# A change to a kernel

A Trainium2 kernel in Tile. Each change is traced through the code before it is run; then its result is given, and at the end why.

## The inputs

From the reference program:

~~~python
D_MODEL = 1024
BATCH = 1
SEQ = 1024
DEPTH = 1
MEM_LEN = 256
HD = 64
SB_HEADS = 8
FOX_HEADS = 8
MEM_HEADS = 4
MEM_HD = 128
D_SB = SB_HEADS * HD
D_FOX = FOX_HEADS * HD
D_MEM = MEM_HEADS * MEM_HD
N_BRANCH = 3
D_FF = 4 * D_MODEL
BLOCK_Q = 128
EPS = 1e-6
NEG_INF = -1e30
SPLITS = (D_SB, D_SB, D_SB, D_FOX, D_FOX, D_FOX, FOX_HEADS, D_MEM, N_BRANCH * D_MODEL)
D_IN = sum(SPLITS)
kernel_name = "hybrid_stickbreak_fox_memory_block"
_drawn_inputs = setup_inputs
def setup_inputs(seed: int = 0) -> dict:
    key = jax.random.key(seed)
    ks = jax.random.split(key, 20)
    def w(k, shape, fan_in):
        return jax.random.normal(k, shape, jnp.float32) * fan_in ** -0.5
    def gain(k, shape):
        return 1.0 + 0.02 * jax.random.normal(k, shape, jnp.float32)
    L = DEPTH
    return {
        "x": jax.random.normal(ks[0], (BATCH, SEQ, D_MODEL), jnp.float32),
        "mem": jax.random.normal(ks[1], (BATCH, MEM_LEN, D_MODEL), jnp.float32),
        "g_mix_norm": gain(ks[2], (L, D_MODEL)),
        "g_mem_norm": gain(ks[3], (L, D_MODEL)),
        "w_in": w(ks[4], (L, D_MODEL, D_IN), D_MODEL),
        "b_forget": 3.0 + 0.5 * jax.random.normal(ks[5], (L, FOX_HEADS), jnp.float32),
        "g_fox_q": gain(ks[6], (L, HD)),
        "g_fox_k": gain(ks[7], (L, HD)),
        "g_mem_q": gain(ks[8], (L, MEM_HD)),
        "g_mem_k": gain(ks[9], (L, MEM_HD)),
        "w_mem_kv": w(ks[10], (L, D_MODEL, 2 * D_MEM), D_MODEL),
        "w_branch_sb": w(ks[11], (L, D_SB, D_MODEL), D_SB),
        "w_branch_fox": w(ks[12], (L, D_FOX, D_MODEL), D_FOX),
        "w_branch_mem": w(ks[13], (L, D_MEM, D_MODEL), D_MEM),
        "w_out": w(ks[14], (L, D_MODEL, D_MODEL), D_MODEL),
        "g_mlp_norm": gain(ks[15], (L, D_MODEL)),
        "w_ff_up": w(ks[16], (L, D_MODEL, D_FF), D_MODEL),
        "w_ff_down": w(ks[17], (L, D_FF, D_MODEL), D_FF),
    }
def setup_inputs(seed=0):
    import zlib
    import numpy as np
    out = dict(_drawn_inputs(seed))
    spreads = {}
    factors = {'g_mix_norm': 5.439,
     'g_mem_norm': 8.0,
     'g_fox_q': 8.0,
     'g_fox_k': 8.0,
     'g_mem_q': 8.0,
     'g_mem_k': 8.0,
     'g_mlp_norm': 9.261}
    for name, (base, spread) in spreads.items():
        noise = np.random.default_rng([zlib.crc32(name.encode()), seed]).standard_normal(out[name].shape)
        drawn = base * np.exp(spread * noise) if base else spread * noise
        out[name] = __import__('jax').numpy.asarray(drawn.astype(out[name].dtype))
    for name, factor in factors.items():
        out[name] = (out[name] * factor).astype(out[name].dtype)
    return out
~~~

## The kernel

This version passes the check below. Parts that the changes do not touch are left out, as marked.

~~~python
from contextlib import ExitStack
import numpy as np
import concourse.bacc as _bacc
import concourse.bass as bass
import concourse.tile as tile
from concourse import mybir
from concourse.bass_utils import run_bass_kernel_spmd as _run
from concourse.masks import make_identity
from concourse._compat import with_exitstack
F32 = mybir.dt.float32
F32R = mybir.dt.float32r
I32 = mybir.dt.int32
AF = mybir.ActivationFunctionType
ALU = mybir.AluOpType
AX = mybir.AxisListType
P = 128
S = 1024
D = 1024
KD = D // P
ST = S // P
MEM = 256
HD = 64
DFF = 4096
EPS = 1e-6
NEG = -1e30
WS = 4 * 264
C_SBQ, C_SBK, C_SBV = 0, 512, 1024
C_FXQ, C_FXK, C_FXV = 1536, 2048, 2560
C_F, C_MQ, C_G = 3072, 3080, 3592
def f32(ap):
    return ap.bitcast(F32)
# ... lines 32 to 52 left out
):
    nc = tc.nc
    uid = [0]
    def nm(s):
        uid[0] += 1
        return f"{s}{uid[0]}"
    class Pool:
        def __init__(self, name, side=None, **tags):
            self.tags = tags
            self.cm = tc.tile_pool(name=name, bufs=1, reuse_waits="tile",
                                   **({"side": side} if side else {}))
            self.p = self.cm.__enter__()
        def t(self, tag, shape, dt=F32):
            return self.p.tile(shape, dt, tag=tag, name=nm(tag), bufs=self.tags[tag])
        def close(self):
            self.cm.__exit__(None, None, None)
    C = Pool("c", st=24, st16=8, ss=4)
    dram = ctx.enter_context(tc.tile_pool(name="dram", bufs=1, space=bass.MemoryType.DRAM))
    psum = ctx.enter_context(tc.tile_pool(name="ps", bufs=1, space=bass.MemoryType.PSUM))
    PSB = {"pp": 2, "sc": 3, "tr": 2, "pv": 1}
    def bank(tag):
        return psum.tile([P, 512], F32, tag=tag, name=nm(tag), bufs=PSB[tag])
    flip = [0]
    ROT = ("pp", "sc", "sc", "pp", "sc")
    def mmbank():
        flip[0] += 1
        return bank(ROT[flip[0] % 5])
    ident = C.p.tile([P, P], F32, tag="ident", name="ident")
    make_identity(nc, ident)
    tri = C.p.tile([P, P], F32, tag="tri", name="tri")
    nc.gpsimd.memset(tri, 0.0)
    nc.gpsimd.affine_select(out=tri, in_=tri, pattern=[[-1, P]], compare_op=ALU.is_ge,
                            fill=NEG, base=0, channel_multiplier=1)
    sm = C.p.tile([P, 8], F32, tag="sm", name="sm")
    zero, one = sm[:, 0:1], sm[:, 1:2]
    nc.vector.memset(zero, 0.0)
    nc.vector.memset(one, 1.0)
    gq2, gk2, gmq, gmk, bfg = (sm[:, i:i + 1] for i in range(2, 7))
    for h in range(2):
        nc.sync.dma_start(gq2[h * HD:(h + 1) * HD], g_fq)
        nc.sync.dma_start(gk2[h * HD:(h + 1) * HD], g_fk)
    nc.sync.dma_start(gmq, g_mq)
    nc.sync.dma_start(gmk, g_mk)
    nc.sync.dma_start(bfg[:8], b_forget)
    nc.vector.tensor_scalar(gq2, gq2, HD ** -0.5, None, ALU.mult)
    nc.vector.tensor_scalar(gmq, gmq, P ** -0.5, None, ALU.mult)
    o_scr = [dram.tile([512, S], F32, name=f"o_scr{b}", tag=f"o_scr{b}") for b in range(3)]
    gate_scr = dram.tile([3 * D, S], F32, name="gate_scr", tag="gate_scr")
    fq_scr = dram.tile([8, 4, S], F32, name="fq_scr", tag="fq_scr")
    fk_scr = dram.tile([8, 4, S], F32, name="fk_scr", tag="fk_scr")
    def stat(n, dt=F32):
        return (C.t("st", [P, 2], dt) if n <= 2 else C.t("st16", [P, 16], dt))[:, :n]
    def rsqrt(ss, n, inv):
        v = stat(n)
        nc.vector.tensor_scalar(v, ss, inv, EPS, ALU.mult, ALU.add)
        y0 = stat(n, I32)
        nc.vector.tensor_scalar(y0, v.bitcast(I32), -0.5, 1597463007.0, ALU.mult, ALU.add)
        y = y0.bitcast(F32)
        for _ in range(3):
            a = stat(n)
            nc.vector.scalar_tensor_tensor(a, y, -0.5, y, ALU.mult, ALU.mult)
            nc.vector.tensor_tensor(a, a, v, ALU.mult)
            y2 = stat(n)
            nc.vector.scalar_tensor_tensor(y2, a, 1.5, y, ALU.add, ALU.mult)
            y = y2
        return y
    def load_w(pieces, kk, n, pool=None):
        pool = pool or W
        raw = W.t("raw", [P, WS])[:, :kk * n].rearrange("p (k n) -> p k n", n=n)
        for off, src in pieces:
            m = src.shape[1]
            nc.sync.dma_start(raw[:, :, off:off + m], src.rearrange("(k p) n -> p k n", p=P))
        hi = pool.t("whi", [P, WS], F32R)[:, :kk * n].rearrange("p (k n) -> p k n", n=n)
        lo = pool.t("wlo", [P, WS], F32R)[:, :kk * n].rearrange("p (k n) -> p k n", n=n)
        nc.scalar.activation(hi, raw, AF.Copy)
        nc.vector.tensor_tensor(lo, raw, f32(hi), ALU.subtract)
        return hi, lo
    def mm3(ps, pairs):
        n = len(pairs)
        for i, ((lh, ll), (rh, rl)) in enumerate(pairs):
            nc.tensor.matmul(ps, lh, rh, start=(i == 0), stop=False)
            nc.tensor.matmul(ps, lh, rl, start=False, stop=False)
            nc.tensor.matmul(ps, ll, rh, start=False, stop=(i == n - 1))
    def normed_T(xt, gb, hi, lo, c0, scratch):
        ss = stat(1)
        xs = scratch()
        nc.scalar.activation(xs, xt, AF.Square, accum_out=ss)
        r = rsqrt(ss, 1, 1.0 / D)
        nc.vector.scalar_tensor_tensor(xs, xt, r, gb, ALU.mult, ALU.mult)
        for k4 in range(2):
            tr = bank("tr")
            for j in range(4):
                k = 4 * k4 + j
                nc.tensor.transpose(tr[:, j * P:(j + 1) * P], xs[:, k * P:(k + 1) * P], ident)
            tr4 = tr.rearrange("p (k s) -> p k s", s=P)
            h_ = hi[:, 4 * k4:4 * k4 + 4, c0:c0 + P]
            nc.scalar.activation(h_, tr4, AF.Copy)
            nc.vector.tensor_tensor(lo[:, 4 * k4:4 * k4 + 4, c0:c0 + P], tr4, f32(h_), ALU.subtract)
    def g_broadcast(pool, tag, g):
        gb = pool.t(tag, [P, D])
        nc.sync.dma_start(gb, g.partition_broadcast(P))
        return gb
    H = Pool("h", side="right", hi=1, lo=1)
    W = Pool("w", raw=2, whi=3, wlo=3)
    A = Pool("a", v=2, pth=3, ptl=2, e=3, r=2, o=3)
    N = Pool("n0", gb=2, xt=3, xs=3)
    hTh = H.t("hi", [P, KD, S], F32R)
    hTl = H.t("lo", [P, KD, S], F32R)
    vt = A.t("v", [P, 4096], F32R)
    mhh = vt[:, :2048].rearrange("p (k s) -> p k s", k=KD)
    mhl = vt[:, 2048:].rearrange("p (k s) -> p k s", k=KD)
    gb = g_broadcast(N, "gb", g_memn)
    for m in range(2):
        mt = N.t("xt", [P, D])
        nc.sync.dma_start(mt, mem[m * P:(m + 1) * P, :])
        normed_T(mt, gb, mhh, mhl, m * P, lambda: N.t("xs", [P, D]))
    gb = g_broadcast(N, "gb", g_mix)
    for s in range(ST):
        xt = N.t("xt", [P, D])
        nc.sync.dma_start(xt, x[s * P:(s + 1) * P, :])
        normed_T(xt, gb, hTh, hTl, s * P, lambda: N.t("xs", [P, D]))
    N.close()
    B = Pool("b", q=4, q2=4, k1=6, k2=6)
    vt = A.t("v", [P, 4096], F32R)
    mkh = vt[:, 0:1024].rearrange("p (h m) -> p h m", h=4)
    mkl = vt[:, 1024:2048].rearrange("p (h m) -> p h m", h=4)
    mvh = vt[:, 2048:3072].rearrange("p (j e) -> p j e", j=2)
    mvl = vt[:, 3072:4096].rearrange("p (j e) -> p j e", j=2)
    def head_stats(ps, ss, hd):
        sq = A.t("o", [P, 512])[:, :256]
        nc.scalar.activation(sq, ps, AF.Square)
        nc.vector.tensor_reduce(ss, sq.rearrange("p (h d) -> p h d", d=hd), AX.X, ALU.add)
    def natural(w2, hh, hl, s, n=256):
        ps = bank("pp")[:, :n]
        mm3(ps, [((hh[:, k, s * P:(s + 1) * P], hl[:, k, s * P:(s + 1) * P]),
                  (w2[k // 4][0][:, k % 4, :], w2[k // 4][1][:, k % 4, :])) for k in range(KD)])
        return ps
    def halves(w, cols):
        res = []
        for h in range(2):
            rows = slice(h * 512, (h + 1) * 512)
            pieces, off = [], 0
            for c0, n in cols:
                pieces.append((off, w[rows, c0:c0 + n]))
                off += n
            res.append(load_w(pieces, 4, off))
        return res
    for c in range(2):
        w2 = halves(w_kv, [(c * 256, 256)])
        raw = A.t("e", [P, D])[:, :512].rearrange("p (m d) -> p m d", m=2)
        ss = stat(4)
        for m in range(2):
            ps = natural(w2, mhh, mhl, m)
            nc.vector.tensor_copy(raw[:, m, :], ps)
            head_stats(ps, ss[:, 2 * m:2 * m + 2], P)
        r = rsqrt(ss, 4, 1.0 / P)
        raw4 = raw.rearrange("p m (h d) -> p (m h) d", h=2)
        nc.vector.tensor_tensor(raw4, raw4, r.unsqueeze(2).to_broadcast([P, 4, P]), ALU.mult)
        tr = bank("tr")
        for h in range(2):
            for m in range(2):
                nc.tensor.transpose(tr[:, (2 * h + m) * P:(2 * h + m + 1) * P],
                                    raw[:, m, h * P:(h + 1) * P], ident)
        dh = vt[:, 512 * c:512 * c + 512]
        dl = vt[:, 1024 + 512 * c:1024 + 512 * c + 512]
        nc.scalar.activation(dh, tr, AF.Copy, scale=gmk)
        nc.vector.scalar_tensor_tensor(dl, tr, gmk, f32(dh), ALU.mult, ALU.subtract)
    for c in range(2):
        w2 = halves(w_kv, [(512 + c * 256, 256)])
        for m in range(2):
            ps = natural(w2, mhh, mhl, m)
            dh = mvh[:, m, c * 256:(c + 1) * 256]
            nc.scalar.activation(dh, ps, AF.Copy)
            nc.vector.tensor_tensor(mvl[:, m, c * 256:(c + 1) * 256], ps, f32(dh), ALU.subtract)
    def mem_attention(h, half, qh, ql):
        pt_ = A.t("e", [P, D])
        pr = pt_.rearrange("p (t m) -> p t m", m=MEM)
        l = stat(4)
        for t2 in range(2):
            sc = bank("sc")
            for j in range(2):
                t = 2 * t2 + j
                mm3(sc[:, j * MEM:(j + 1) * MEM],
                    [((qh[:, t * P:(t + 1) * P], ql[:, t * P:(t + 1) * P]), (mkh[:, h, :], mkl[:, h, :]))])
            mx = stat(2)
            nc.vector.tensor_reduce(mx, sc.rearrange("p (t m) -> p t m", m=MEM), AX.X, ALU.max)
            nc.vector.tensor_scalar(mx, mx, -1.0, None, ALU.mult)
            for j in range(2):
                t = 2 * t2 + j
                nc.scalar.activation(pr[:, t, :], sc[:, j * MEM:(j + 1) * MEM], AF.Exp,
                                     bias=mx[:, j:j + 1], accum_out=l[:, t:t + 1])
        rl = stat(4)
        nc.vector.reciprocal(rl, l)
        for t in range(4):
            nc.vector.tensor_scalar(pr[:, t, :], pr[:, t, :], rl[:, t:t + 1], None, ALU.mult)
        pv = bank("pv")
        pairs = []
        for j in range(2):
            tr = bank("tr")
            for t in range(4):
                nc.tensor.transpose(tr[:, t * P:(t + 1) * P], pr[:, t, j * P:(j + 1) * P], ident)
            ph = A.t("pth", [P, 512], F32R)
            pl = A.t("ptl", [P, 512], F32R)
            nc.scalar.activation(ph, tr, AF.Copy)
            nc.vector.tensor_tensor(pl, tr, f32(ph), ALU.subtract)
            pairs.append(((mvh[:, j, h * P:(h + 1) * P], mvl[:, j, h * P:(h + 1) * P]), (ph, pl)))
        mm3(pv, pairs)
        ot = A.t("o", [P, 512])
        nc.scalar.activation(ot, pv, AF.Copy)
        nc.sync.dma_start(o_scr[2][h * P:(h + 1) * P, half * 512:(half + 1) * 512], ot)
    def mem_queries():
        for c in range(2):
            w2 = halves(w_in, [(C_MQ + c * 256, 256)])
            for half in range(2):
                raw = A.t("r", [P, D]).rearrange("p (t d) -> p t d", t=4)
                ss = stat(8)
                for t in range(4):
                    ps = natural(w2, hTh, hTl, 4 * half + t)
                    nc.vector.tensor_copy(raw[:, t, :], ps)
                    head_stats(ps, ss[:, 2 * t:2 * t + 2], P)
                r = rsqrt(ss, 8, 1.0 / P)
                raw8 = raw.rearrange("p t (h d) -> p (t h) d", h=2)
                nc.vector.tensor_tensor(raw8, raw8, r.unsqueeze(2).to_broadcast([P, 8, P]), ALU.mult)
                qs = []
                for h in range(2):
                    tr = bank("tr")
                    for t in range(4):
                        nc.tensor.transpose(tr[:, t * P:(t + 1) * P], raw[:, t, h * P:(h + 1) * P], ident)
                    qh = B.t("q", [P, 512], F32R)
                    ql = B.t("q2", [P, 512], F32R)
                    nc.scalar.activation(qh, tr, AF.Copy, scale=gmq)
                    nc.vector.scalar_tensor_tensor(ql, tr, gmq, f32(qh), ALU.mult, ALU.subtract)
                    qs.append((2 * c + h, half, qh, ql))
                yield qs
    def transposed(w, hh, hl, half):
        ps = bank("pp")
        mm3(ps, [((w[0][:, k, :], w[1][:, k, :]),
                  (hh[:, k, half * 512:half * 512 + 512], hl[:, k, half * 512:half * 512 + 512]))
                 for k in range(KD)])
        return ps
    def values(c0, extra=None):
        vt = A.t("v", [P, 4096], F32R).rearrange("p (s h d) -> p s h d", s=ST, h=4)
        w2 = halves(w_in, [(c0, 256 + (8 if extra is not None else 0))])
        for s in range(ST):
            ps = natural(w2, hTh, hTl, s, 264 if extra is not None else 256)
            p4 = ps[:, :256].rearrange("p (h d) -> p h d", h=4)
            nc.scalar.activation(vt[:, s, :, 0:HD], p4, AF.Copy)
            nc.vector.tensor_tensor(vt[:, s, :, HD:P], p4, f32(vt[:, s, :, 0:HD]), ALU.subtract)
            if extra is not None:
                nc.vector.tensor_copy(extra[:, s * 8:(s + 1) * 8], ps[:, 256:264])
            yield vt
    def causal_pv(h4, vt, g, es, ob, oc):
        pv = bank("pv")[:, :256]
        js = list(range(2 * g + 1, -1, -1))
        for b in range(g + 1):
            tr = bank("tr")
            ph = A.t("pth", [P, 512], F32R)
            pl = A.t("ptl", [P, 512], F32R)
            lo_c = 0
            for jj in range(2):
                j = js[2 * b + jj]
                for a in range(2):
                    if j > 2 * g + a:
                        nc.gpsimd.memset(f32(ph[:, 0:P]), 0.0)
                        nc.gpsimd.memset(f32(pl[:, 0:P]), 0.0)
                        lo_c = P
                        continue
                    nc.tensor.transpose(tr[:, jj * 256 + a * P:jj * 256 + (a + 1) * P],
                                        es[a][:, j * P:(j + 1) * P], ident)
            nc.scalar.activation(ph[:, lo_c:], tr[:, lo_c:], AF.Copy)
            nc.vector.tensor_tensor(pl[:, lo_c:], tr[:, lo_c:], f32(ph[:, lo_c:]), ALU.subtract)
            for jj in range(2):
                j = js[2 * b + jj]
                for i, p in enumerate((ph, pl)):
                    nc.tensor.matmul(pv, vt[:, j, h4, :], p[:, jj * 256:(jj + 1) * 256],
                                     start=(b == 0 and jj == 0 and i == 0),
                                     stop=(b == g and jj == 1 and i == 1))
        o = ob[:HD, oc:oc + 256]
        nc.scalar.activation(o, pv[HD:P, :], AF.Copy)
        nc.vector.tensor_tensor(o, o, pv[0:HD, :], ALU.add)
    def chunks(i):
        res, n = [], P * (i + 1)
        for c in range(0, n, 512):
            m = min(512, n - c)
            res.append((c, max(m, 256), m))
        return res
# ... lines 339 to 348 left out
                nc.tensor.matmul(sc, q, h["k1"][ci][:, :m], start=True, stop=False)
                nc.tensor.matmul(sc, q, h["k2"][ci][:, :m], start=False, stop=True)
# ... lines 351 to 361 left out
    def fox_scores(h, g):
        es = []
        for a in range(2):
# ... lines 365 to 367 left out
            q = h["q"][i // 4][:, (i % 4) * P:(i % 4 + 1) * P]
            q2 = h["q2"][i // 4][:68, (i % 4) * P:(i % 4 + 1) * P]
            ch = chunks(i)
            mx, l, scs = stat(2), stat(2), []
            for ci, (c, m, u) in enumerate(ch):
                sc = bank("sc")[:, :m]
                nc.tensor.matmul(sc, q, h["k1"][ci][:, :m], start=True, stop=False)
                nc.tensor.matmul(sc, q2, h["k2"][ci][:68, :m], start=False, stop=True)
                if c + u == n:
                    dg = sc[:, u - P:u]
                    nc.vector.tensor_tensor(dg, dg, tri, ALU.add)
                nc.vector.tensor_reduce(mx[:, ci:ci + 1], sc[:, :u], AX.X, ALU.max)
                scs.append(sc)
            nx = stat(1)
            if len(ch) == 2:
                nc.vector.tensor_tensor(nx, mx[:, 0:1], mx[:, 1:2], ALU.max)
                nc.vector.tensor_scalar(nx, nx, -1.0, None, ALU.mult)
            else:
                nc.vector.tensor_scalar(nx, mx[:, 0:1], -1.0, None, ALU.mult)
            for ci, (c, m, u) in enumerate(ch):
                nc.scalar.activation(e[:, c:c + u], scs[ci][:, :u], AF.Exp, bias=nx,
                                     accum_out=l[:, ci:ci + 1])
# ... lines 390 to 398 left out
    def new_heads(keys):
        return [{k: [None, None] for k in keys} for _ in range(2)]
    def sb_proj(p, heads):
        w = load_w([(0, w_in[:, C_SBQ + p * P:C_SBQ + (p + 1) * P])], 8, P)
        for half in range(2):
            ps = transposed(w, hTh, hTl, half)
            for b in range(2):
                q = heads[b]["q"][half] = B.t("q", [P, 512], F32R)
                src = ps[b * HD:(b + 1) * HD, :]
                nc.scalar.activation(q[:HD], src, AF.Copy)
                nc.vector.tensor_tensor(q[HD:], src, f32(q[:HD]), ALU.subtract)
        yield
        w = load_w([(0, w_in[:, C_SBK + p * P:C_SBK + (p + 1) * P])], 8, P)
        for half in range(2):
            ps = transposed(w, hTh, hTl, half)
            for b in range(2):
                k1 = heads[b]["k1"][half] = B.t("k1", [P, 512], F32R)
                k2 = heads[b]["k2"][half] = B.t("k2", [P, 512], F32R)
                src = ps[b * HD:(b + 1) * HD, :]
                nc.scalar.activation(k1[:HD], src, AF.Copy)
                nc.scalar.activation(k1[HD:], src, AF.Copy)
                nc.vector.tensor_tensor(k2[:HD], src, f32(k1[:HD]), ALU.subtract)
                nc.vector.tensor_tensor(k2[HD:], src, f32(k1[:HD]), ALU.subtract)
        yield
    def fox_proj(p, heads):
        w2 = halves(w_in, [(C_FXQ + p * P, P), (C_FXK + p * P, P)])
        for half in range(2):
            raw = A.t("r", [P, D]).rearrange("p (t d) -> p t d", t=4)
            ss = C.t("ss", [P, 16])
            for t in range(4):
                ps = natural(w2, hTh, hTl, 4 * half + t)
                nc.scalar.activation(raw[:, t, :], ps, AF.Copy)
                head_stats(ps, ss[:, 4 * t:4 * t + 4], HD)
                if t < 3:
                    yield
            r = rsqrt(ss, 16, 1.0 / HD)
            raw16 = raw.rearrange("p t (h d) -> p (t h) d", h=4)
            nc.vector.tensor_tensor(raw16, raw16, r.unsqueeze(2).to_broadcast([P, 16, HD]), ALU.mult)
            trs = []
            for qk in range(2):
                tr = bank("tr")
                for t in range(4):
                    nc.tensor.transpose(tr[:, t * P:(t + 1) * P], raw[:, t, qk * P:(qk + 1) * P], ident)
                g_ = (gq2, gk2)[qk]
                for b in range(2):
                    hs = slice(b * HD, (b + 1) * HD)
                    cols = slice(half * 512, half * 512 + 512)
                    src = tr[hs, :]
                    if qk == 0:
                        q = heads[b]["q"][half] = B.t("q", [P, 512], F32R)
                        q2 = heads[b]["q2"][half] = B.t("q2", [P, 512], F32R)
                        nc.sync.dma_start(f32(q2[HD:HD + 4, :]), fq_scr[2 * p + b, :, cols])
                        nc.scalar.activation(q[:HD], src, AF.Copy, scale=g_[hs])
                        nc.scalar.activation(q2[:HD], src, AF.Copy, scale=g_[hs])
                        nc.vector.scalar_tensor_tensor(q[HD:], src, g_[hs], f32(q[:HD]),
                                                       ALU.mult, ALU.subtract)
                    else:
                        k1 = heads[b]["k1"][half] = B.t("k1", [P, 512], F32R)
                        k2 = heads[b]["k2"][half] = B.t("k2", [P, 512], F32R)
                        nc.sync.dma_start(f32(k2[HD:HD + 4, :]), fk_scr[2 * p + b, :, cols])
                        nc.scalar.activation(k1[:HD], src, AF.Copy, scale=g_[hs])
                        nc.scalar.activation(k1[HD:], src, AF.Copy, scale=g_[hs])
                        nc.vector.scalar_tensor_tensor(k2[:HD], src, g_[hs], f32(k1[:HD]),
                                                       ALU.mult, ALU.subtract)
            yield
    def gates(b, func):
        for n in range(b * KD, (b + 1) * KD):
            w = load_w([(0, w_in[:, C_G + n * P:C_G + (n + 1) * P])], 8, P)
            for half in range(2):
                ps = transposed(w, hTh, hTl, half)
                gt = A.t("o", [P, 512])
                nc.scalar.activation(gt, ps, func)
                nc.sync.dma_start(gate_scr[n * P:(n + 1) * P, half * 512:(half + 1) * 512], gt)
            yield
    def forget_rows(fn):
        y = A.t("r", [P, D])[:8]
        for half in range(2):
            ps = bank("pp")
            for t in range(4):
                s = 4 * half + t
                nc.tensor.transpose(ps[:8, t * P:(t + 1) * P], fn[:, s * 8:(s + 1) * 8], ident)
            nc.vector.tensor_scalar(y[:, half * 512:half * 512 + 512], ps[:8, :], bfg[:8], None, ALU.add)
        e = A.t("r", [P, D])[:8]
        nc.vector.scalar_tensor_tensor(e, y, -1.0, y, ALU.mult, ALU.min)
        nc.scalar.activation(e, e, AF.Exp)
        nc.scalar.activation(e, e, AF.Ln, bias=one[:8])
        nc.vector.scalar_tensor_tensor(y, y, 0.0, e, ALU.min, ALU.subtract)
        nc.vector.tensor_tensor_scan(out=y, data0=y, data1=zero[:8].to_broadcast([8, S]), initial=0.0,
                                     op0=ALU.add, op1=ALU.add)
        for half in range(2):
            cols = slice(half * 512, half * 512 + 512)
            yh = y[:, cols]
            for sgn, dst, r0, o0 in ((1.0, fq_scr, 0, 2), (-1.0, fk_scr, 2, 0)):
                fh = A.t("pth", [P, 512], F32R)[:8]
                fl = A.t("ptl", [P, 512], F32R)[:8]
                nc.scalar.activation(fh, yh, AF.Copy, scale=sgn)
                nc.vector.scalar_tensor_tensor(fl, yh, sgn, f32(fh), ALU.mult, ALU.subtract)
                nc.sync.dma_start(dst[:, r0, cols], f32(fh))
                nc.sync.dma_start(dst[:, r0 + 1, cols], f32(fl))
                on = A.t("pth", [P, 512], F32R)[:8]
                nc.gpsimd.memset(f32(on), 1.0)
                nc.sync.dma_start(dst[:, o0, cols], f32(on))
                nc.sync.dma_start(dst[:, o0 + 1, cols], f32(on))
    class Fill:
        def __init__(self):
            self.q = []
        def add(self, gen, n):
            self.q.append([gen, n])
        def left(self):
            return sum(n for _, n in self.q)
        def step(self, n):
            while n > 0 and self.q:
                try:
                    next(self.q[0][0])
                    self.q[0][1] -= 1
                    n -= 1
                except StopIteration:
                    self.q.pop(0)
        def drain(self):
            while self.q:
                self.step(1)
    def attend(scores, heads, vt, hbase, scr, fills):
        seq = [(b, g) for b in range(2) for g in range(4)]
        es = scores(heads[0], 0)
        ob = None
        for n, (b, g) in enumerate(seq):
            nxt = scores(heads[seq[n + 1][0]], seq[n + 1][1]) if n + 1 < len(seq) else None
            fills(n)
            if g % 2 == 0:
                ob = A.t("o", [P, 512])
            causal_pv((hbase + b) % 4, vt, g, es, ob, (g % 2) * 256)
            if g % 2 == 1:
                r0 = (hbase + b) * HD
                nc.sync.dma_start(scr[r0:r0 + HD, (g // 2) * 512:(g // 2) * 512 + 512], ob[:HD, :])
            es = nxt
    def run(gen):
        last = None
        for last in gen:
            pass
        return last
    holder = {}
    def values_to(key, c0, extra=None):
        for vt in values(c0, extra):
            holder[key] = vt
            yield
    fox_order = (2, 3, 0, 1)
    fn = C.p.tile([P, 64], F32, tag="fn", name="fn")
    heads = new_heads(("q", "k1", "k2"))
    prev = []
    for qs in mem_queries():
# ... lines 549 to 552 left out
    for q_ in prev:
        mem_attention(*q_)
    run(values_to("sb0", C_SBV))
    gate_fill = Fill()
    gate_fill.add(gates(2, AF.Sigmoid), 8)
    gate_fill.add(gates(0, AF.Sigmoid), 8)
    for p in range(4):
        nh = new_heads(("q", "q2", "k1", "k2"))
        late = Fill()
        if p < 3:
            late.add(sb_proj(p + 1, nh), 2)
        else:
            late.add(fox_proj(fox_order[0], nh), 8)
        def fills(n, p=p, late=late):
            if n % 2 == 0:
                gate_fill.step(1)
            if p == 1 and n == 5:
                run(values_to("sb1", C_SBV + 256))
            if p == 3 and n == 1:
                run(values_to("fx1", C_FXV + 256, fn))
                forget_rows(fn)
            if n >= 4:
                late.step((n % 2) if p < 3 else 2)
        attend(sb_scores, heads, holder["sb0" if p < 2 else "sb1"], 2 * p, o_scr[0], fills)
        late.drain()
        heads = nh
    gate_fill.drain()
    order = ((2, 2), (0, 0), (1, 1))
    def branch(bi, gpool, gtag, ttag):
        b, sc_ = order[bi]
        os_ = [None] * 4
        ks = (2, 3, 0, 1)
        for k in ks:
            raw = W.t("raw", [P, WS])[:, :S]
            nc.sync.dma_start(raw, o_scr[sc_][k * P:(k + 1) * P, :])
            oh, ol = O.t("oh", [P, S], F32R), O.t("ol", [P, S], F32R)
            nc.scalar.activation(oh, raw, AF.Copy)
            nc.vector.tensor_tensor(ol, raw, f32(oh), ALU.subtract)
            os_[k] = (oh, ol)
        for d2 in range(4):
            w = load_w([(0, w_br[b][:, d2 * 256:(d2 + 1) * 256])], 4, 256)
            for dd in range(2):
                d = 2 * d2 + dd
                gt = gpool.t(gtag, [P, S])
                nc.sync.dma_start(gt, gate_scr[b * D + d * P:b * D + (d + 1) * P, :])
                if b == 1:
                    nc.scalar.activation(gt, gt, AF.Sigmoid)
                for half in range(2):
                    cols = slice(half * 512, half * 512 + 512)
                    ps = bank("pp") if bi < 2 else mmbank()
                    mm3(ps, [((w[0][:, k, dd * P:(dd + 1) * P], w[1][:, k, dd * P:(dd + 1) * P]),
                              (os_[k][0][:, cols], os_[k][1][:, cols])) for k in ks])
                    a_ = acc[d][:, cols]
                    if bi == 0:
                        nc.vector.tensor_tensor(a_, ps, gt[:, cols], ALU.mult)
                        continue
                    tm = gpool.t(ttag, [P, 512])
                    nc.vector.tensor_tensor(tm, ps, gt[:, cols], ALU.mult)
                    nc.vector.tensor_tensor(a_, a_, tm, ALU.add)
                    if bi == 2:
                        nc.scalar.activation(mh[:, d, cols], a_, AF.Copy)
                        nc.vector.tensor_tensor(ml[:, d, cols], a_, f32(mh[:, d, cols]), ALU.subtract)
            yield
    gate_fill.add(gates(1, AF.Copy), 8)
    for n_, p in enumerate(fox_order):
        nh = new_heads(("q", "q2", "k1", "k2"))
        late = Fill()
        if n_ < 3:
            late.add(fox_proj(fox_order[n_ + 1], nh), 8)
        else:
            gate_fill.drain()
            H.close()
            X = Pool("x", side="right", x=8)
            O = Pool("o", side="right", oh=4, ol=4)
            acc = [X.t("x", [P, S]) for _ in range(KD)]
            late.add(branch(0, A, "r", "o"), 4)
            late.add(branch(1, A, "r", "o"), 4)
        def fills(n, n_=n_, late=late):
            if n_ == 0 and n == 1:
                run(values_to("fx0", C_FXV))
            if n_ < 3:
                if n in (0, 2, 3):
                    gate_fill.step(1)
                if n >= 4:
                    late.step(2)
            else:
                late.step(1)
        attend(fox_scores, heads, holder["fx0" if p < 2 else "fx1"], 2 * p, o_scr[1], fills)
        late.drain()
        heads = nh
    B.close()
    A.close()
    M = Pool("m", h=1, l=1)
    G = Pool("g", gt=3, tmp=2)
    mh = M.t("h", [P, KD, S], F32R)
    ml = M.t("l", [P, KD, S], F32R)
    run(branch(2, G, "gt", "tmp"))
    G.close()
    O.close()
    H2 = Pool("h2", side="right", hi=1, lo=1)
    N = Pool("n", gb=1, xs=1)
    h2h, h2l = H2.t("hi", [P, KD, S], F32R), H2.t("lo", [P, KD, S], F32R)
    gb = g_broadcast(N, "gb", g_mlp)
    xm = []
    for s in range(ST):
        t = X.t("x", [P, D])
        nc.sync.dma_start(t, x[s * P:(s + 1) * P, :])
        xm.append(t)
    for c in range(4):
        w2 = halves(w_out, [(c * 256, 256)])
        for s in range(ST):
            ps = mmbank()[:, :256]
            ts_ = slice(s * P, (s + 1) * P)
            mm3(ps, [((mh[:, k, ts_], ml[:, k, ts_]),
                      (w2[k // 4][0][:, k % 4, :], w2[k // 4][1][:, k % 4, :])) for k in range(KD)])
            a_ = xm[s][:, c * 256:(c + 1) * 256]
            nc.vector.tensor_tensor(a_, a_, ps, ALU.add)
            if c == 3:
                normed_T(xm[s], gb, h2h, h2l, s * P, lambda: N.t("xs", [P, D]))
    N.close()
    M.close()
    U = Pool("u", uh=6, ul=6, t=4, whi=2, wlo=2)
    NF = DFF // P
    us = [None] * NF
    def up(f):
        w = load_w([(0, w_up[:, f * P:(f + 1) * P])], 8, P)
        uh, ul = U.t("uh", [P, S], F32R), U.t("ul", [P, S], F32R)
        for half in range(2):
            cols = slice(half * 512, half * 512 + 512)
            ps = mmbank()
            mm3(ps, [((w[0][:, k, :], w[1][:, k, :]), (h2h[:, k, cols], h2l[:, k, cols]))
# ... lines 684 to 691 left out
        cs = slice(ch * 512, ch * 512 + 512)
        w2 = [load_w([(0, w_down[(4 * fc + 2 * j) * P:(4 * fc + 2 * j + 2) * P, cs])], 2, 512, U)
              for j in range(2)]
# ... lines 695 to 703 left out
    NC_ = NF // 4
# ... lines 705 to 722 left out
def kernel(x, mem, g_mix_norm, g_mem_norm, w_in, b_forget, g_fox_q, g_fox_k, g_mem_q, g_mem_k,
# ... lines 724 to 733 left out
    aps = {k: nc.dram_tensor(k, v.shape, F32, kind="ExternalInput").ap() for k, v in arrays.items()}
    out = nc.dram_tensor("out_0_dram", (S, D), F32, kind="ExternalOutput").ap()
# ... lines 736 to 744 left out
~~~

## The check

Each version is built for the chip and then run in the instruction-level simulator with its race detector on. The run must end, and the outputs must be finite and agree with the reference within bounds. A version can fail by a data race, a semaphore race, a deadlock, NaN or inf, wrong values, a read of memory that it has not written, or a refusal by the build. The simulator fills memory that was never written with NaN and refuses most reads of bytes that still belong to an earlier tile. Tile gives a tile its slot at its first write; tiles of one tag take their slots in the order in which the code first writes them, while other ready work may be reordered; a deadlock over slots is found when the kernel is built. The race detector takes semaphore waits and drains, with what follows from them, as order. Queue order serves between TensorE's matmuls and transposes, except in the row-tile case below; on another engine it does not order a compute instruction's write after an earlier compute instruction's read, whatever the distance. It also counts as data races, when nothing orders them, two engines on one PSUM bank and 32-partition quadrant, reads included; two matmuls from different row tiles of one tiling mode into one bank and quadrant; and two Pool instructions in which different Q7 cores both read or both write the same 16 partitions, the cores being counted from each operand's start partition. A wait on an engine's compute instruction covers its earlier compute instructions. Most reads of SBUF or PSUM bytes last written under another tensor's name are refused, padding included.

## Change 1, to the kernel above

~~~diff
--- before.py
+++ after.py
@@ -69,11 +69,11 @@
     C = Pool("c", st=24, st16=8, ss=4)
     dram = ctx.enter_context(tc.tile_pool(name="dram", bufs=1, space=bass.MemoryType.DRAM))
     psum = ctx.enter_context(tc.tile_pool(name="ps", bufs=1, space=bass.MemoryType.PSUM))
-    PSB = {"pp": 2, "sc": 3, "tr": 2, "pv": 1}
+    PSB = {"pp": 3, "sc": 2, "tr": 2, "pv": 1}
     def bank(tag):
         return psum.tile([P, 512], F32, tag=tag, name=nm(tag), bufs=PSB[tag])
     flip = [0]
-    ROT = ("pp", "sc", "sc", "pp", "sc")
+    ROT = ("pp", "sc", "pp", "sc", "pp")
     def mmbank():
         flip[0] += 1
         return bank(ROT[flip[0] % 5])
@@ -88,14 +88,6 @@
     nc.vector.memset(zero, 0.0)
     nc.vector.memset(one, 1.0)
     gq2, gk2, gmq, gmk, bfg = (sm[:, i:i + 1] for i in range(2, 7))
-    for h in range(2):
-        nc.sync.dma_start(gq2[h * HD:(h + 1) * HD], g_fq)
-        nc.sync.dma_start(gk2[h * HD:(h + 1) * HD], g_fk)
-    nc.sync.dma_start(gmq, g_mq)
-    nc.sync.dma_start(gmk, g_mk)
-    nc.sync.dma_start(bfg[:8], b_forget)
-    nc.vector.tensor_scalar(gq2, gq2, HD ** -0.5, None, ALU.mult)
-    nc.vector.tensor_scalar(gmq, gmq, P ** -0.5, None, ALU.mult)
     o_scr = [dram.tile([512, S], F32, name=f"o_scr{b}", tag=f"o_scr{b}") for b in range(3)]
     gate_scr = dram.tile([3 * D, S], F32, name="gate_scr", tag="gate_scr")
     fq_scr = dram.tile([8, 4, S], F32, name="fq_scr", tag="fq_scr")
@@ -133,58 +125,87 @@
             nc.tensor.matmul(ps, lh, rh, start=(i == 0), stop=False)
             nc.tensor.matmul(ps, lh, rl, start=False, stop=False)
             nc.tensor.matmul(ps, ll, rh, start=False, stop=(i == n - 1))
-    def normed_T(xt, gb, hi, lo, c0, scratch):
+    def sum_squares(xt, junk):
         ss = stat(1)
-        xs = scratch()
-        nc.scalar.activation(xs, xt, AF.Square, accum_out=ss)
+        nc.scalar.activation(junk, xt, AF.Square, accum_out=ss)
+        return ss
+    def normed_T(xt, g2, hi, lo, c0, pool, ss, by_pool=False):
+        if by_pool:
+            xg = pool.t("xg", [P, D])
+            for k4 in range(2):
+                cs = slice(k4 * 512, k4 * 512 + 512)
+                nc.gpsimd.tensor_tensor(xg[:, cs], xt[:, cs], g2[k4], ALU.mult)
         r = rsqrt(ss, 1, 1.0 / D)
-        nc.vector.scalar_tensor_tensor(xs, xt, r, gb, ALU.mult, ALU.mult)
+        xh = []
+        for k4 in range(2):
+            cs = slice(k4 * 512, k4 * 512 + 512)
+            xs = pool.t("xs", [P, 512])
+            if by_pool:
+                nc.vector.tensor_scalar(xs, xg[:, cs], r, None, ALU.mult)
+            else:
+                nc.vector.scalar_tensor_tensor(xs, xt[:, cs], r, g2[k4], ALU.mult, ALU.mult)
+            xh.append(xs)
         for k4 in range(2):
             tr = bank("tr")
             for j in range(4):
-                k = 4 * k4 + j
-                nc.tensor.transpose(tr[:, j * P:(j + 1) * P], xs[:, k * P:(k + 1) * P], ident)
+                nc.tensor.transpose(tr[:, j * P:(j + 1) * P], xh[k4][:, j * P:(j + 1) * P], ident)
             tr4 = tr.rearrange("p (k s) -> p k s", s=P)
             h_ = hi[:, 4 * k4:4 * k4 + 4, c0:c0 + P]
             nc.scalar.activation(h_, tr4, AF.Copy)
             nc.vector.tensor_tensor(lo[:, 4 * k4:4 * k4 + 4, c0:c0 + P], tr4, f32(h_), ALU.subtract)
-    def g_broadcast(pool, tag, g):
-        gb = pool.t(tag, [P, D])
-        nc.sync.dma_start(gb, g.partition_broadcast(P))
-        return gb
+    def g_broadcast(pool, g):
+        row = pool.t("row", [1, D + P])
+        nc.vector.memset(row[:, D:], 1.0)
+        nc.sync.dma_start(row[:, :D], g)
+        res = []
+        for half in range(2):
+            b = bank("sc")
+            nc.tensor.matmul(b, row[:, D:], row[:, half * 512:half * 512 + 512], start=True, stop=True)
+            res.append(b)
+        return res
     H = Pool("h", side="right", hi=1, lo=1)
     W = Pool("w", raw=2, whi=3, wlo=3)
-    A = Pool("a", v=2, pth=3, ptl=2, e=3, r=2, o=3)
-    N = Pool("n0", gb=2, xt=3, xs=3)
+    A = Pool("a", v=2, pth=2, ptl=2, e=3, r=2, o=3, ob=1)
+    N = Pool("n0", gb=1, xt=3, xj=1, xs=2, xg=1, row=1)
     hTh = H.t("hi", [P, KD, S], F32R)
     hTl = H.t("lo", [P, KD, S], F32R)
     vt = A.t("v", [P, 4096], F32R)
     mhh = vt[:, :2048].rearrange("p (k s) -> p k s", k=KD)
     mhl = vt[:, 2048:].rearrange("p (k s) -> p k s", k=KD)
-    gb = g_broadcast(N, "gb", g_memn)
+    mts = []
     for m in range(2):
         mt = N.t("xt", [P, D])
         nc.sync.dma_start(mt, mem[m * P:(m + 1) * P, :])
-        normed_T(mt, gb, mhh, mhl, m * P, lambda: N.t("xs", [P, D]))
-    gb = g_broadcast(N, "gb", g_mix)
-    for s in range(ST):
-        xt = N.t("xt", [P, D])
-        nc.sync.dma_start(xt, x[s * P:(s + 1) * P, :])
-        normed_T(xt, gb, hTh, hTl, s * P, lambda: N.t("xs", [P, D]))
-    N.close()
-    B = Pool("b", q=4, q2=4, k1=6, k2=6)
+        mts.append(mt)
+    gbm = g_broadcast(N, g_memn)
+    for m in range(2):
+        normed_T(mts[m], gbm, mhh, mhl, m * P, N, sum_squares(mts[m], N.t("xg", [P, D])))
+    gbx = N.t("gb", [P, D])
+    for half, b in enumerate(g_broadcast(N, g_mix)):
+        nc.scalar.activation(gbx[:, half * 512:half * 512 + 512], b, AF.Copy)
+    gbx = [gbx[:, :512], gbx[:, 512:]]
+    nc.sync.dma_start(gmk, g_mk)
+    def norm_x(s0, s1):
+        for s in range(s0, s1):
+            xt = N.t("xt", [P, D])
+            nc.sync.dma_start(xt, x[s * P:(s + 1) * P, :])
+            ss = sum_squares(xt, N.t("xj", [P, D]))
+            normed_T(xt, gbx, hTh, hTl, s * P, N, ss, True)
     vt = A.t("v", [P, 4096], F32R)
     mkh = vt[:, 0:1024].rearrange("p (h m) -> p h m", h=4)
     mkl = vt[:, 1024:2048].rearrange("p (h m) -> p h m", h=4)
     mvh = vt[:, 2048:3072].rearrange("p (j e) -> p j e", j=2)
     mvl = vt[:, 3072:4096].rearrange("p (j e) -> p j e", j=2)
     def head_stats(ps, ss, hd):
-        sq = A.t("o", [P, 512])[:, :256]
+        sq = A.t("o", [P, 512])
         nc.scalar.activation(sq, ps, AF.Square)
         nc.vector.tensor_reduce(ss, sq.rearrange("p (h d) -> p h d", d=hd), AX.X, ALU.add)
-    def natural(w2, hh, hl, s, n=256):
-        ps = bank("pp")[:, :n]
-        mm3(ps, [((hh[:, k, s * P:(s + 1) * P], hl[:, k, s * P:(s + 1) * P]),
+    def natural(w2, hh, hl, s, n=256, cnt=2):
+        ps = bank("pp")[:, :cnt * n]
+        for i in range(cnt):
+            ts_ = slice((s + i) * P, (s + i + 1) * P)
+            mm3(ps[:, i * n:(i + 1) * n],
+                [((hh[:, k, ts_], hl[:, k, ts_]),
                   (w2[k // 4][0][:, k % 4, :], w2[k // 4][1][:, k % 4, :])) for k in range(KD)])
         return ps
     def halves(w, cols):
@@ -199,12 +220,12 @@
         return res
     for c in range(2):
         w2 = halves(w_kv, [(c * 256, 256)])
+        norm_x(2 * c, 2 * c + 2)
         raw = A.t("e", [P, D])[:, :512].rearrange("p (m d) -> p m d", m=2)
         ss = stat(4)
-        for m in range(2):
-            ps = natural(w2, mhh, mhl, m)
-            nc.vector.tensor_copy(raw[:, m, :], ps)
-            head_stats(ps, ss[:, 2 * m:2 * m + 2], P)
+        ps = natural(w2, mhh, mhl, 0)
+        nc.vector.tensor_copy(raw, ps.rearrange("p (m d) -> p m d", m=2))
+        head_stats(ps, ss, P)
         r = rsqrt(ss, 4, 1.0 / P)
         raw4 = raw.rearrange("p m (h d) -> p (m h) d", h=2)
         nc.vector.tensor_tensor(raw4, raw4, r.unsqueeze(2).to_broadcast([P, 4, P]), ALU.mult)
@@ -219,11 +240,20 @@
         nc.vector.scalar_tensor_tensor(dl, tr, gmk, f32(dh), ALU.mult, ALU.subtract)
     for c in range(2):
         w2 = halves(w_kv, [(512 + c * 256, 256)])
-        for m in range(2):
-            ps = natural(w2, mhh, mhl, m)
-            dh = mvh[:, m, c * 256:(c + 1) * 256]
-            nc.scalar.activation(dh, ps, AF.Copy)
-            nc.vector.tensor_tensor(mvl[:, m, c * 256:(c + 1) * 256], ps, f32(dh), ALU.subtract)
+        norm_x(4 + 2 * c, 6 + 2 * c)
+        ps = natural(w2, mhh, mhl, 0).rearrange("p (m d) -> p m d", m=2)
+        dh = mvh[:, :, c * 256:(c + 1) * 256]
+        nc.scalar.activation(dh, ps, AF.Copy)
+        nc.vector.tensor_tensor(mvl[:, :, c * 256:(c + 1) * 256], ps, f32(dh), ALU.subtract)
+    for h in range(2):
+        nc.sync.dma_start(gq2[h * HD:(h + 1) * HD], g_fq)
+        nc.sync.dma_start(gk2[h * HD:(h + 1) * HD], g_fk)
+    nc.sync.dma_start(gmq, g_mq)
+    nc.sync.dma_start(bfg[:8], b_forget)
+    nc.vector.tensor_scalar(gq2, gq2, HD ** -0.5, None, ALU.mult)
+    nc.vector.tensor_scalar(gmq, gmq, P ** -0.5, None, ALU.mult)
+    N.close()
+    B = Pool("b", q=4, q2=4, k1=6, k2=6)
     def mem_attention(h, half, qh, ql):
         pt_ = A.t("e", [P, D])
         pr = pt_.rearrange("p (t m) -> p t m", m=MEM)
@@ -266,10 +296,10 @@
             for half in range(2):
                 raw = A.t("r", [P, D]).rearrange("p (t d) -> p t d", t=4)
                 ss = stat(8)
-                for t in range(4):
+                for t in range(0, 4, 2):
                     ps = natural(w2, hTh, hTl, 4 * half + t)
-                    nc.vector.tensor_copy(raw[:, t, :], ps)
-                    head_stats(ps, ss[:, 2 * t:2 * t + 2], P)
+                    nc.vector.tensor_copy(raw[:, t:t + 2, :], ps.rearrange("p (t d) -> p t d", t=2))
+                    head_stats(ps, ss[:, 2 * t:2 * t + 4], P)
                 r = rsqrt(ss, 8, 1.0 / P)
                 raw8 = raw.rearrange("p t (h d) -> p (t h) d", h=2)
                 nc.vector.tensor_tensor(raw8, raw8, r.unsqueeze(2).to_broadcast([P, 8, P]), ALU.mult)
@@ -293,11 +323,13 @@
     def values(c0, extra=None):
         vt = A.t("v", [P, 4096], F32R).rearrange("p (s h d) -> p s h d", s=ST, h=4)
         w2 = halves(w_in, [(c0, 256 + (8 if extra is not None else 0))])
-        for s in range(ST):
-            ps = natural(w2, hTh, hTl, s, 264 if extra is not None else 256)
-            p4 = ps[:, :256].rearrange("p (h d) -> p h d", h=4)
-            nc.scalar.activation(vt[:, s, :, 0:HD], p4, AF.Copy)
-            nc.vector.tensor_tensor(vt[:, s, :, HD:P], p4, f32(vt[:, s, :, 0:HD]), ALU.subtract)
+        cnt = 1 if extra is not None else 2
+        for s in range(0, ST, cnt):
+            ps = natural(w2, hTh, hTl, s, 264 if extra is not None else 256, cnt)
+            p4 = ps[:, :256 * cnt].rearrange("p (s h d) -> p s h d", s=cnt, h=4)
+            vs = vt[:, s:s + cnt]
+            nc.scalar.activation(vs[:, :, :, 0:HD], p4, AF.Copy)
+            nc.vector.tensor_tensor(vs[:, :, :, HD:P], p4, f32(vs[:, :, :, 0:HD]), ALU.subtract)
             if extra is not None:
                 nc.vector.tensor_copy(extra[:, s * 8:(s + 1) * 8], ps[:, 256:264])
             yield vt
@@ -372,7 +404,7 @@
             for ci, (c, m, u) in enumerate(ch):
                 sc = bank("sc")[:, :m]
                 nc.tensor.matmul(sc, q, h["k1"][ci][:, :m], start=True, stop=False)
-                nc.tensor.matmul(sc, q2, h["k2"][ci][:68, :m], start=False, stop=True)
+                holder["mm"] = nc.tensor.matmul(sc, q2, h["k2"][ci][:68, :m], start=False, stop=True)
                 if c + u == n:
                     dg = sc[:, u - P:u]
                     nc.vector.tensor_tensor(dg, dg, tri, ALU.add)
@@ -425,11 +457,11 @@
         for half in range(2):
             raw = A.t("r", [P, D]).rearrange("p (t d) -> p t d", t=4)
             ss = C.t("ss", [P, 16])
-            for t in range(4):
+            for t in range(0, 4, 2):
                 ps = natural(w2, hTh, hTl, 4 * half + t)
-                nc.scalar.activation(raw[:, t, :], ps, AF.Copy)
-                head_stats(ps, ss[:, 4 * t:4 * t + 4], HD)
-                if t < 3:
+                nc.scalar.activation(raw[:, t:t + 2, :], ps.rearrange("p (t d) -> p t d", t=2), AF.Copy)
+                head_stats(ps, ss[:, 4 * t:4 * t + 8], HD)
+                if t < 2:
                     yield
             r = rsqrt(ss, 16, 1.0 / HD)
             raw16 = raw.rearrange("p t (h d) -> p (t h) d", h=4)
@@ -499,6 +531,7 @@
                 nc.gpsimd.memset(f32(on), 1.0)
                 nc.sync.dma_start(dst[:, o0, cols], f32(on))
                 nc.sync.dma_start(dst[:, o0 + 1, cols], f32(on))
+    holder = {}
     class Fill:
         def __init__(self):
             self.q = []
@@ -525,7 +558,7 @@
             nxt = scores(heads[seq[n + 1][0]], seq[n + 1][1]) if n + 1 < len(seq) else None
             fills(n)
             if g % 2 == 0:
-                ob = A.t("o", [P, 512])
+                ob = A.t("ob", [P, 512])
             causal_pv((hbase + b) % 4, vt, g, es, ob, (g % 2) * 256)
             if g % 2 == 1:
                 r0 = (hbase + b) * HD
@@ -536,7 +569,6 @@
         for last in gen:
             pass
         return last
-    holder = {}
     def values_to(key, c0, extra=None):
         for vt in values(c0, extra):
             holder[key] = vt
@@ -562,7 +594,7 @@
         if p < 3:
             late.add(sb_proj(p + 1, nh), 2)
         else:
-            late.add(fox_proj(fox_order[0], nh), 8)
+            late.add(fox_proj(fox_order[0], nh), 4)
         def fills(n, p=p, late=late):
             if n % 2 == 0:
                 gate_fill.step(1)
@@ -572,25 +604,27 @@
                 run(values_to("fx1", C_FXV + 256, fn))
                 forget_rows(fn)
             if n >= 4:
-                late.step((n % 2) if p < 3 else 2)
+                late.step((n % 2) if p < 3 else 1)
         attend(sb_scores, heads, holder["sb0" if p < 2 else "sb1"], 2 * p, o_scr[0], fills)
         late.drain()
         heads = nh
     gate_fill.drain()
     order = ((2, 2), (0, 0), (1, 1))
-    def branch(bi, gpool, gtag, ttag):
-        b, sc_ = order[bi]
-        os_ = [None] * 4
-        ks = (2, 3, 0, 1)
-        for k in ks:
-            raw = W.t("raw", [P, WS])[:, :S]
-            nc.sync.dma_start(raw, o_scr[sc_][k * P:(k + 1) * P, :])
-            oh, ol = O.t("oh", [P, S], F32R), O.t("ol", [P, S], F32R)
-            nc.scalar.activation(oh, raw, AF.Copy)
-            nc.vector.tensor_tensor(ol, raw, f32(oh), ALU.subtract)
-            os_[k] = (oh, ol)
+    ks = (2, 3, 0, 1)
+    def load_o(bi, k, pool):
+        raw = W.t("raw", [P, WS])[:, :S]
+        nc.sync.dma_start(raw, o_scr[order[bi][1]][k * P:(k + 1) * P, :])
+        oh, ol = pool.t("oh", [P, S], F32R), pool.t("ol", [P, S], F32R)
+        nc.scalar.activation(oh, raw, AF.Copy)
+        nc.vector.tensor_tensor(ol, raw, f32(oh), ALU.subtract)
+        return oh, ol
+    def branch_w(bi, d2):
+        return load_w([(0, w_br[order[bi][0]][:, d2 * 256:(d2 + 1) * 256])], 4, 256)
+    def branch(bi, gpool, gtag, ttag, os_=None, ws=()):
+        b = order[bi][0]
+        os_ = os_ or {k: load_o(bi, k, O) for k in ks}
         for d2 in range(4):
-            w = load_w([(0, w_br[b][:, d2 * 256:(d2 + 1) * 256])], 4, 256)
+            w = ws[d2] if d2 < len(ws) else branch_w(bi, d2)
             for dd in range(2):
                 d = 2 * d2 + dd
                 gt = gpool.t(gtag, [P, S])
@@ -618,7 +652,7 @@
         nh = new_heads(("q", "q2", "k1", "k2"))
         late = Fill()
         if n_ < 3:
-            late.add(fox_proj(fox_order[n_ + 1], nh), 8)
+            late.add(fox_proj(fox_order[n_ + 1], nh), 4)
         else:
             gate_fill.drain()
             H.close()
@@ -634,25 +668,37 @@
                 if n in (0, 2, 3):
                     gate_fill.step(1)
                 if n >= 4:
+                    late.step(1)
+            elif n < 6:
+                late.step(1)
+            elif n == 6:
+                with tc.issue_after(holder["mm"].ins):
                     late.step(2)
-            else:
-                late.step(1)
+                B.close()
+                holder["O2"] = Pool("o2", side="right", oh=4, ol=4)
+                holder["of"] = {k: load_o(2, k, holder["O2"]) for k in ks[:3]}
         attend(fox_scores, heads, holder["fx0" if p < 2 else "fx1"], 2 * p, o_scr[1], fills)
         late.drain()
         heads = nh
-    B.close()
+    O2, of = holder["O2"], holder["of"]
+    ws = [branch_w(2, d2) for d2 in range(2)]
+    of[ks[3]] = load_o(2, ks[3], O2)
     A.close()
     M = Pool("m", h=1, l=1)
-    G = Pool("g", gt=3, tmp=2)
+    G = Pool("g", gt=2, tmp=1)
     mh = M.t("h", [P, KD, S], F32R)
     ml = M.t("l", [P, KD, S], F32R)
-    run(branch(2, G, "gt", "tmp"))
+    run(branch(2, G, "gt", "tmp", of, ws))
     G.close()
+    O2.close()
     O.close()
     H2 = Pool("h2", side="right", hi=1, lo=1)
-    N = Pool("n", gb=1, xs=1)
+    N = Pool("n", gb=1, xs=2)
+    sq8 = N.p.tile([P, 32], F32, tag="sq8", name="sq8")
     h2h, h2l = H2.t("hi", [P, KD, S], F32R), H2.t("lo", [P, KD, S], F32R)
-    gb = g_broadcast(N, "gb", g_mlp)
+    gb = N.t("gb", [P, D])
+    nc.sync.dma_start(gb, g_mlp.partition_broadcast(P))
+    gb = [gb[:, :512], gb[:, 512:]]
     xm = []
     for s in range(ST):
         t = X.t("x", [P, D])
@@ -667,8 +713,11 @@
                       (w2[k // 4][0][:, k % 4, :], w2[k // 4][1][:, k % 4, :])) for k in range(KD)])
             a_ = xm[s][:, c * 256:(c + 1) * 256]
             nc.vector.tensor_tensor(a_, a_, ps, ALU.add)
+            nc.scalar.activation(ps, a_, AF.Square, accum_out=sq8[:, 4 * s + c:4 * s + c + 1])
             if c == 3:
-                normed_T(xm[s], gb, h2h, h2l, s * P, lambda: N.t("xs", [P, D]))
+                ss = stat(1)
+                nc.vector.tensor_reduce(ss, sq8[:, 4 * s:4 * s + 4], AX.X, ALU.add)
+                normed_T(xm[s], gb, h2h, h2l, s * P, N, ss)
     N.close()
     M.close()
     U = Pool("u", uh=6, ul=6, t=4, whi=2, wlo=2)
~~~

### Trace

1. The diff, hunk by hunk:
 - PSUM split becomes pp 3, sc 2, tr 2, pv 1; ROT is remapped.
 - Loads and scaling of `gq2 gk2 gmq gmk bfg` move later.
 - `normed_T` takes two gain halves, a precomputed `ss`, 512-wide `xs` tiles and an optional Pool multiply. `g_broadcast` becomes a K=1 matmul into two sc banks.
 - Pool A: pth 3→2, new ob=1. Pool n0: gb, xt, xj, xs, xg, row. The norm of x is spread over the four memory-KV passes; N closes and B opens after them.
 - `head_stats` and `natural` work on two row blocks in one bank; callers and `values` follow.
 - fox_scores stores its last matmul in `holder["mm"]`; `holder` moves up. fox_proj yields 4 times.
 - `branch` splits into `load_o` and `branch_w`. At n_=3, n=6: `issue_after`, B closed, O2 opened, three loads. G shrinks, O2 closes before O.
 - Final norm: squares written to `ps`, sums in `sq8`.

2. PSUM count: 3+2+2+1 = 8 banks of 2 KiB, all eight. ROT names only pp and sc.

3. Can two sc banks starve fox_scores? For i=7, `chunks` gives two chunks, so `scs` holds two banks until the Exp pair. The a=0 pair frees them by writing its `e`. With e=3, the current group holds two slots and a=0 of the next takes the third. The a=1 matmuls then fill both sc banks and wait for an e slot, which `causal_pv` frees using only tr and pv. The fills use pp, and fox_proj also tr; none of them uses sc. No cycle. mem_attention holds one sc at a time. The body of sb_scores is partly left out, as is `down`; nothing is concluded from them.

4. `g_broadcast`: `row` is [1,1152]. Columns 1024..1151 are memset to 1.0 and 0..1023 loaded, so both matmul operands are written. Output is 512 fp32, one bank each, start=True. The memory gains stay in PSUM as in1 of `scalar_tensor_tensor`, with xt in SBUF; the Trainium skill's PSUM page allows VectorE at most one PSUM tensor input, and there is one. The mix broadcast needs the same two sc banks, traced after both memory norms read them, so it waits on release. The second `row` likewise waits for the first matmuls. The declared shape of g lies in left-out lines.

5. Does Pool touch PSUM? `gbx` is copied to SBUF by ScalarE first, then sliced; xg, xt and g2 are all SBUF. Both Pool instructions start at partition 0, so each core stays with its own 16 partitions.

6. n0 slots: mts take xt 1 and 2, x block 0 takes 3, block 1 waits for mts[0]. xs=2 and one `normed_T` needs exactly two, both freed by its own transposes. xg serves as Square scratch for m=0,1, then as the Pool product. norm_x covers 0-2, 2-4, 4-6, 6-8: all eight blocks before hTh is used by queries.

7. Moved small loads: `gmk` is loaded before the KV loop reads it as a scale. gq2, gmq and bfg are loaded before mem_queries, forget_rows and fox_proj. The scaling of gq2 and gmq follows their DMAs and is tracked.

8. `natural` twice in one bank: columns 0..255 complete, then start=True for 256..511. That clears bits, not data, and the first group is finished, so its values survive. Shapes: KV gives ss width 4 = 512/128; mem queries 2t:2t+4 for t=0,2 cover 0..8; fox 4t:4t+8 covers 0..16 with 512/64 = 8. The mhh slice reaches 256, its width. `values` with extra uses cnt=1, n=264; without, cnt=2, n=256, 512 columns, s=0,2,4,6. The two slices of `vs` are [P,2,4,64], three free dims, matching p4.

9. pth=2: mem_attention keeps two ph live until `mm3`, which fits. forget_rows frees fh and `on` by their DMAs. causal_pv holds one per b. With ob=1, the next pair's first write waits for the previous DMA, already traced, so it only stalls.

10. fox_proj timing: next calls at n=4..7 emit block pair 0, half 0 complete, pair, half 1 complete. At n=5 scores for seq[6] are traced and heads[0] is free, giving two q slots for half 0. At n=7 all scores are traced, so half 1 can wait for the others. k1 has six slots, four needed at first. Yields are 4, as `late.add` says.

11. n_=3, n=6: `nxt` for seq[7] is traced before fills, so no B read comes after `B.close()`. `holder["mm"]` is that group's last matmul. Could the added edge loop? mm needs q, k and a sc bank freed by a=0's Exp, which has the third e slot; none needs the branch matmuls. Six single steps plus two give 8 yields; the last StopIteration falls to drain. Left stack top is B; right stack is X, O, then O2, closed in reverse.

12. Data for the early loads: order[2]=(1,1), so o_scr[1], k = 2,3,0. fox_order = 2,3,0,1 has finished those rows (p*128); k=1 loads after attend of p=1. oh=4, ol=4 suffice. O2 writes wait on B tile readers up to mm, with raw=2 moving after that. The two early weights use two of whi=3.

13. Space in bytes per partition. C: 512+512+32+256+192+512+256 = 2272. W: 8*4224 = 33792. A: 32768+4096+4096+12288+8192+6144+2048 = 69632, as before. The main phase, with B 40960 and H 65536, totals 212192, unchanged, against about 212992. The O2 phase: 2272+33792+69632+3*32768 = 204000. The M phase: 2272+33792+65536+10240+98304 = 210144, below the passing peak. The n0 phase swaps B for 4096+12288+4096+4096+4096+4608 = 33280, smaller. Final norm: 2272+33792+65536+8320+32768+65536 = 208224. Padding of small tiles affects the unchanged peak equally, and adds at most the little `sq8` pad elsewhere.

14. Final norm: `activation(ps, a_, Square)` writes fp32 to PSUM, legal. It comes after VectorE's read of ps and its write of a_, both tracked by tile. sq8 columns 4s..4s+3 are all written by c=3, before the reduce. The sum equals the full row's squares since each a_ is final at its c. xs=2 fits, and `gb` is loaded whole before slicing.

15. Forecast: no printed line breaks order, shape, space or slots. The riskiest access is the O2 writes over B's bytes, closed by `nxt` being traced before `B.close()` and by the per-tile reuse waits. What remains is the unseen sb_scores and down use of two sc banks, and the g source shape. A pass is expected.

Verdict before the run: it passes the check (chance of passing: 82 in 100).

### Result

The version passed the check.

## Why change 1 passed

A near version read memory that it had not written, or went out of bounds:

~~~text
RuntimeError: Attempt to read data for sbuf tensor sm_73 (id: 8) accessed memory that's uninitialized
~~~

From that version to this one (the hunks that bear on the fault; 7 others are left out):

~~~diff
--- before.py
+++ after.py
@@ -185,4 +185,5 @@
         nc.scalar.activation(gbx[:, half * 512:half * 512 + 512], b, AF.Copy)
     gbx = [gbx[:, :512], gbx[:, 512:]]
+    nc.sync.dma_start(gmk, g_mk)
     def norm_x(s0, s1):
         for s in range(s0, s1):
@@ -249,5 +250,4 @@
         nc.sync.dma_start(gk2[h * HD:(h + 1) * HD], g_fk)
     nc.sync.dma_start(gmq, g_mq)
-    nc.sync.dma_start(gmk, g_mk)
     nc.sync.dma_start(bfg[:8], b_forget)
     nc.vector.tensor_scalar(gq2, gq2, HD ** -0.5, None, ALU.mult)
~~~

The easiest place to break was the moved load of the small gains. `gmk` is a column of the tile `sm`, written only by `nc.sync.dma_start(gmk, g_mk)`. Its first readers are in the first `w_kv` loop: `nc.scalar.activation(dh, tr, AF.Copy, scale=gmk)` and the `scalar_tensor_tensor` that makes `dl`. The change took the original load away from the top. This version puts it back just after the `gbx` copies and before that loop, so Tile sees a write and makes the readers wait for it.

The near version has the same DMA after both `w_kv` loops, next to the `gmq` load. Its message names `sm_73` as uninitialized. `gmk` is the only column of `sm` whose first reader precedes its load there, so the refused read is likely the ScalarE scale; the message does not name the instruction. Tile orders accesses as they are traced and cannot make a reader wait for a write that comes later in the code.

The deciding rule, that most reads of a never-written byte are refused, comes from the check and the message. `gq2`, `gmq` and `bfg` may load late because their printed readers come later: `mem_queries`, `forget_rows` and `fox_proj`. In the kernel before the change, the early loads protected all of them.

The trace in hindsight. Step 7 decided it: "`gmk` is loaded before the KV loop reads it as a scale". The recounts agree: eight PSUM banks, 212192 bytes in the main phase, 204000 with O2, 210144 with M, 208224 in the final norm. Step 15 ranked the O2 writes as riskiest, while the near version's run broke at `sm`. Step 3 leaned on the `e` allocation in left-out lines of `fox_scores`, and step 4 left the shape of `g` open. The pass settles the doubts about two `sc` banks, that shape, the early `B.close()` and the `issue_after` edge; none of this is a chip run.

To carry over. When loads of several columns of one small tile are moved later, find the first traced reader of each column separately and check that its own load still stands above that reader.
